# A change to a kernel

A Trainium2 kernel in raw Bass. Each change is traced through the code before it is run; then its result is given, and at the end why.

## The inputs

From the reference program:

~~~python
D_MODEL = 1024
BATCH = 1
SEQ = 1024
DEPTH = 2
DEC_BATCH = 8
DEC_SEQ = 8
PAST_LEN = 1024
PAGE_SIZE = 128
HEAD_DIM = 64
A_HEADS = 16
A_KV_HEADS = 4
A_GROUP = A_HEADS // A_KV_HEADS
A_WINDOW = 128
A_Q_W = A_HEADS * HEAD_DIM
A_KV_W = A_KV_HEADS * HEAD_DIM
A_QKV_WIDTH = A_Q_W + 2 * A_KV_W
B_SLOTS = 8
B_PATTERNS = ((128, 1), (512, 4), (2048, 16))
B_N_GROUPS = len(B_PATTERNS)
B_HEADS = B_N_GROUPS * B_SLOTS
B_MAX_WINDOW = max(w for w, _ in B_PATTERNS)
D_FF = -(-8 * D_MODEL // (3 * 256)) * 256
N_A_LAYERS = DEPTH // 2
N_B_LAYERS = DEPTH - N_A_LAYERS
BLOCK = 128
EPS = 1e-6
NEG = -1e30
kernel_name = 'yoco_swa_sink_dilated_decode_step'
_drawn_inputs = setup_inputs
def setup_inputs(seed: int = 0) -> dict:
    key = jax.random.key(seed)
    ks = jax.random.split(key, 18)
    wa = min(A_WINDOW, PAST_LEN)
    wb = min(B_MAX_WINDOW, PAST_LEN)
    def nrm(k, shape, scale=1.0):
        return scale * jax.random.normal(k, shape, jnp.float32)
    return {
        'x_prompt': nrm(ks[0], (BATCH, SEQ, D_MODEL)),
        'x_sample': nrm(ks[1], (DEC_BATCH, DEC_SEQ, D_MODEL)),
        'cache_a_k': nrm(ks[2], (N_A_LAYERS, DEC_BATCH, wa, A_KV_HEADS, HEAD_DIM)),
        'cache_a_v': nrm(ks[3], (N_A_LAYERS, DEC_BATCH, wa, A_KV_HEADS, HEAD_DIM)),
        'cache_b_k': nrm(ks[4], (DEC_BATCH, wb, B_SLOTS, HEAD_DIM)),
        'cache_b_v': nrm(ks[5], (DEC_BATCH, wb, B_SLOTS, HEAD_DIM)),
        'g_attn': 1.0 + nrm(ks[6], (DEPTH, D_MODEL), 0.05),
        'g_ffn': 1.0 + nrm(ks[7], (DEPTH, D_MODEL), 0.05),
        'w_qkv_a': nrm(ks[8], (N_A_LAYERS, D_MODEL, A_QKV_WIDTH), D_MODEL ** -0.5),
        'sinks_a': nrm(ks[9], (N_A_LAYERS, A_HEADS), 0.5),
        'w_o_a': nrm(ks[10], (N_A_LAYERS, A_Q_W, D_MODEL), A_Q_W ** -0.5),
        'g_kv': 1.0 + nrm(ks[11], (D_MODEL,), 0.05),
        'w_kv_s': nrm(ks[12], (D_MODEL, 2 * B_SLOTS * HEAD_DIM), D_MODEL ** -0.5),
        'w_q_b': nrm(ks[13], (N_B_LAYERS, D_MODEL, B_HEADS * HEAD_DIM), D_MODEL ** -0.5),
        'w_o_b': nrm(ks[14], (N_B_LAYERS, B_SLOTS * HEAD_DIM, D_MODEL), (B_SLOTS * HEAD_DIM) ** -0.5),
        'w_gate_up': nrm(ks[15], (DEPTH, D_MODEL, 2 * D_FF), D_MODEL ** -0.5),
        'w_down': nrm(ks[16], (DEPTH, D_FF, D_MODEL), D_FF ** -0.5),
        'g_final': 1.0 + nrm(ks[17], (D_MODEL,), 0.05),
    }
def setup_inputs(seed=0):
    import zlib
    import numpy as np
    out = dict(_drawn_inputs(seed))
    spreads = {}
    factors = {}
    for name, (base, spread) in spreads.items():
        noise = np.random.default_rng([zlib.crc32(name.encode()), seed]).standard_normal(out[name].shape)
        drawn = base * np.exp(spread * noise) if base else spread * noise
        out[name] = __import__('jax').numpy.asarray(drawn.astype(out[name].dtype))
    for name, factor in factors.items():
        out[name] = (out[name] * factor).astype(out[name].dtype)
    return out
~~~

## The kernel

This version passes the check below. Parts that the changes do not touch are left out, as marked.

~~~python
import numpy as np
import concourse.bass as bass
from concourse import mybir
from concourse.alu_op_type import AluOpType as ALU
F32 = mybir.dt.float32
F32R = mybir.dt.float32r
ACT = mybir.ActivationFunctionType
P = 128
DM = 1024
SEQ = 1024
NEWB, NEWT = 8, 8
NEW = NEWB * NEWT
TOK = SEQ + NEW
KT = DM // P
HD = 64
A_HEADS, A_KV, A_GRP = 16, 4, 4
B_SLOTS = 8
PATTERNS = ((128, 1), (512, 4), (2048, 16))
NG = len(PATTERNS)
# ... lines 20 to 27 left out
MT = -(-TOK // P)
# ... lines 29 to 46 left out
        self.first, self.groups, self.count, self.depth, self.order = {}, {}, {}, {}, []
# ... lines 48 to 59 left out
        at = self.order.index(name) + 1
# ... lines 61 to 64 left out
def program(nc, t):
    from contextlib import ExitStack
    ctx = ExitStack()
    with ctx:
        base = [16512]
        def at(name, shape, off, dt=F32):
            return nc.alloc_sbuf_tensor_at(name, shape, dt, offset=off)
        def take(nbytes):
            off = base[0]
# ... lines 74 to 78 left out
        XH = at("XH", [P, KT * TOK + 64], o_xh, F32R)
# ... lines 80 to 84 left out
        IDN = at("IDN", [P, P], take(512))
# ... lines 86 to 93 left out
        SM = at("SM", [P, 96], take(384))
        R = base[0]
        assert R + 80000 <= 229344, R
        HH = at("HH", [P, FCH[0] * TOK], R, F32R)
        HL = at("HL", [P, FCH[0] * TOK], R + FCH[0] * W4, F32R)
        GT = at("GT", [P, TOK], R + 52224)
        HT = at("HT", [P, TOK], R + 56576)
        SQ = at("SQ", [P, 2, TOK], R + 60928)
        RB = at("RB", [P, TOK], R + 71680)
        SQS = at("SQS", [P, MT * P], R + 76032)
        YT = at("YT", [P, KT, TOK], R)
        QA = at("QA", [P, 8 * SEQ], R)
        KA = at("KA", [P, 2 * TOK], R + 32768)
        VA = at("VA", [P, MT, 256], R + 41472)
# ... lines 108 to 114 stand in the diff
        KCA = at("KCA", [P, NEWB, 2, P], R)
        VCA = at("VCA", [P, NEWB, 256], R + 8192)
        PSA = at("PSA", [P, NEWB, 192], R + 16384)
        PTA = at("PTA", [P, NEWB, P], R + 22528)
        PTN = at("PTN", [P, NEWB, P], R + 26624)
        TSA = at("TSA", [P, P + 120], R + 30720)
        QB = at("QB", [P, 12 * SEQ], R)
        KB = at("KB", [P, 4 * SEQ], R + 49152)
        QNB = at("QNB", [P, 12, NEW], R + 65536)
        KNB = at("KNB", [P, 4, NEW], R + 68608)
        VNB = at("VNB", [P, 512], R + 69632)
        VST = at("VST", [P, MT, 512], R)
        VG = [at("VG0", [P, 8, 512], o_xh), at("VG1", [P, 8, 512], o_xh + 16384)]
        KP = [at("KP4", [P, 4 * SEQ], o_xl), at("KP16", [P, 4 * SEQ], o_xl + 16384)]
        TAB = [at("TAB1", [P, 8, 256], o_raw), at("TAB4", [P, 8, 256], R), at("TAB16", [P, 8, P], R + 8192)]
        UST = [at("UST0", [P, UROW], o_xh + 32768), at("UST1", [P, UROW], o_xl + 32768)]
        KC = at("KC", [P, 2, 4, KEPT], R + 12288)
        VC = at("VC", [P, 2, 6, 512], R + 36864)
        SQN = at("SQN", [P, NG, 4, 32], o_xl)
        TSB = at("TSB", [P, R16 + R4 + R1], o_xl + 1536)
        TSN = at("TSN", [P, NG, NEW], R + 79872)
        TSW = at("TSW", [P, NG, 120], o_xl + 6144)
# ... lines 137 to 139 left out
        OS = at("OS", [P, P], o_xl + 34400)
        PNB = at("PNB", [P, KEPT + NEW], o_xl + 23968)
        MG = [at("MG0", [P, NG, UROW], o_xl + 27296), at("MG1", [P, NG, UROW], R)]
# ... lines 143 to 149 stand in the diff
            turn mg0 mg1 m_min m_d m_w m_sum m_c m_add m_om m_tr m_hi m_lo rows_out copies""".split()
        S = {n: ctx.enter_context(nc.semaphore("s_" + n)) for n in names}
        xin = [ctx.enter_context(nc.semaphore(f"s_xin{k}")) for k in range(KT)]
        block = ctx.enter_context(nc.Block())
        ds = bass.ds
        def bank_parts(j):
            return ((PS[:, 3 * j:3 * j + 2, 0:384], 0, 768), (PS[:, 3 * j + 2:3 * j + 3, 0:CH[2][1]], 768, CH[2][1]))
        def like(ap, j_cols):
            return ap.rearrange("p (c n) -> p c n", c=2 if j_cols == 768 else 1)
        def loop(eng, lo, hi, body):
            if hi - lo == 1:
                body(lo)
            elif hi > lo:
                with eng.Fori(lo, hi, 1) as i:
                    body(i)
        def groups_done(eng, name):
            for j in range(2):
                eng.wait_ge(S[f"free{j}"], PLAN.groups[name] + PLAN.count[name] // 2)
        def keys_of(b):
            w = t["bk_in"]
            w = w[b] if isinstance(b, int) else w[ds(b, 1)].rearrange("b f k -> (b f) k")
# ... lines 171 to 181 left out
        def store_u(sp, body0, dst, g, lo=0, hi=4):
            def body(b):
                for h in range(2):
                    sp.wait_ge(S[f"onorm{h}"], 8 + body0 + b + 1)
                    d = dst[b, h] if isinstance(b, int) else dst[ds(b, 1), h]
                    if g == 2:
                        for r in range(2):
                            dd = d[r] if isinstance(b, int) else d[:, r].rearrange("b i d -> (b i) d")
                            sp.dma_start(dd, UST[h][64 * r:64 * r + 64, :]).then_inc(S[f"ust{h}"], 16)
                    else:
                        dd = d if isinstance(b, int) else d.rearrange("b p d -> (b p) d")
                        sp.dma_start(dd, UST[h][:]).then_inc(S[f"ust{h}"], 16)
            loop(sp, lo, hi, body)
        def store_q(n, j, r):
            q = QB[:, n * SEQ:(n + 1) * SEQ].rearrange("p (r i) -> p r i", r=r)
            for c, w in ((0, 384), (1, 384), (2, 256)):
                src = PS[:, 3 * j + c, 0:w].rearrange("p (i r) -> p r i", r=r)
                rb = RB[:, 384 * c:384 * c + w].rearrange("p (i r) -> p r i", r=r)
                nc.vector.tensor_tensor(q[:, :, 384 * c // r:(384 * c + w) // r], src, rb, ALU.mult)
            nc.vector.tensor_tensor(QNB[:, n, :], PS[:, 3 * j + 2, 256:320], RB[:, SEQ:TOK], ALU.mult).then_inc(S[f"free{j}"], 1)
        def widths_b(g):
            if g == 0:
                return lambda u, first: P if first and u < 4 else 256
            if g == 1:
                return lambda u, first: P if u < 4 else 256
            return lambda u, first: P
        def v_phase(eng, s, which, dst, is_act):
            for m in range(0 if is_act else 1, MT, 2):
# ... lines 210 to 213 left out
                if is_act:
                    nc.scalar.activation(dst(m), PS[:, m % 6, 0:256], ACT.Copy, scale=RST[:, m:m + 1]).then_inc(S["vev_act"], 1)
                else:
                    nc.vector.tensor_scalar(dst(m), PS[:, m % 6, 0:256], RST[:, m:m + 1], None, ALU.mult).then_inc(S["vev_dve"], 1)
# ... lines 218 to 222 left out
        def _(sp):
            def slab(s, j, nk, src):
# ... lines 225 to 227 left out
                sp.dma_start(RAW[:, j, 0:nk * P], src).then_inc(S[f"raw{j}"], 16)
            def slabs(name, w, skip=0):
                s0, n, nk = PLAN.first[name], PLAN.count[name], PLAN.depth[name]
                def pair(i):
                    for j in range(2):
                        src = w[2 * i + j] if isinstance(i, int) else w[ds(2 * i + j, 1)].rearrange("a p n -> (a p) n")
                        slab(s0 + 2 * i + j, j, nk, src)
                loop(sp, skip, n // 2, pair)
# ... lines 236 to 239 left out
            sp.dma_start(IDN[:], t["ident"]).then_inc(S["const"], 16)
            slabs("vA", t["w_vA"])
            sp.wait_ge(S["sqs"], KT)
# ... lines 243 to 249 stand in the diff
            sp.dma_start(TSA[:], t["tabSA"]).then_inc(S["tsa"], 16)
            sp.dma_start(SINKS[:, 0:1], t["sinkS"]).then_inc(S["tsa"], 16)
            slabs("oA", t["w_oA"])
# ... lines 253 to 258 left out
            slabs("qB", t["w_qB"])
            sp.wait_ge(S["wl"], PLAN.end("qB"))
            sp.dma_start(TAB[0][:], t["tabB1"]).then_inc(S["tab1"], 16)
            sp.wait_ge(S["slab"], PLAN.end("qB"))
            sp.wait_ge(S["vst_out"], 32)
            vrow = t["bv"]
            sp.dma_start(VG[0][:], vrow[0:SEQ].rearrange("(n p) d -> p n d", p=P)).then_inc(S["vg0"], 16)
            v4 = vrow[0:SEQ].rearrange("(c p r) d -> r p c d", r=4, p=P)
            for r in range(4):
# ... lines 268 to 274 stand in the diff
            sp.wait_ge(S["pv"], 64 + 32)
            v16 = vrow[0:SEQ].rearrange("(i n r) d -> r i n d", r=2, n=8)
# ... lines 277 to 283 stand in the diff
            sp.dma_start(VC[:, 1], values_of(1)).then_inc(S["vc1"], 16)
            sp.dma_start(TSB[:], t["tabSB"]).then_inc(S["tsb"], 16)
# ... lines 286 to 296 stand in the diff
            def merge_load(b, j):
                src = t["u"][:, ds(b * P, P), :].rearrange("g p d -> p g d")
                sp.dma_start(MG[j][:], src).then_inc(S[f"mg{j}"], 16)
# ... lines 300 to 330 left out
        def _(pool):
# ... lines 332 to 335 left out
            def scale(name, gain, lo=0, hi=None):
# ... lines 337 to 343 left out
                        nc.gpsimd.tensor_tensor(w, w, g, ALU.mult).then_inc(S["scaled"], 1)
                loop(pool, lo, n // 2 if hi is None else hi, pair)
# ... lines 346 to 364 stand in the diff
            pool.wait_ge(S["vev_act"], 5)
            pool.wait_ge(S["vev_dve"], 4)
# ... lines 367 to 377 stand in the diff
            scale("vB", 2)
            scale("qB", 3, 0, 1)
            groups_done(pool, "kB")
            pool.dma_start(t["bkT"], KB[:]).then_inc(S["rows_out"], 16)
            pool.dma_start(t["bkN"], KNB[:]).then_inc(S["rows_out"], 16)
            pool.wait_ge(S["vev_act"], 15)
            pool.wait_ge(S["vev_dve"], 12)
# ... lines 385 to 416 stand in the diff
                if not first:
                    pool.wait_ge(S["sb_s"], b)
                if merged is not None:
                    pool.wait_ge(S["m_om"], merged)
                for kk in range(2):
                    src = QNB[64 * kk:64 * kk + 64, :, ds(b * NEWT, NEWT)]
                    dst = SQN[64 * kk:64 * kk + 64, :, :, 8 * kk:8 * kk + 8].rearrange("p g a n -> p (g a) n")
                    nc.gpsimd.tensor_copy(dst, src).then_inc(S["sb_stage"], 1)
            def merge(b, j, staged):
                pool.wait_ge(S["sb_stage"], 2 * staged)
                pool.wait_ge(S["m_c"], b + 1)
                c = SM[:, 64:88].unsqueeze(2).to_broadcast([P, 24, HD])
                for g in range(NG):
# ... lines 430 to 458 left out
        def _(act):
            def split_hi(name, x, j):
# ... lines 461 to 467 left out
                nc.scalar.copy(WH[:, j, 0:nk * P], RAW[:, j, 0:nk * P]).then_inc(S["wh"], 1)
# ... lines 469 to 483 left out
            def squares(norm, k, j):
# ... lines 485 to 487 left out
                nc.scalar.activation(SQ[:, j, :], XT[:, ds(k * TOK, TOK)], ACT.Square).then_inc(S["sq"], 1)
            def high(k):
                nc.scalar.copy(XH[:, ds(k * TOK, TOK)], XT[:, ds(k * TOK, TOK)]).then_inc(S["xh"], 1)
# ... lines 491 to 517 left out
            def attention(units0, n_bodies, peel, widths, finish):
                def exp_unit(i, u, w):
                    U = units0 + 8 * i + u
                    act.wait_ge(S["ttr"], U + 1)
                    for kk in range(2):
                        h = 2 * u + kk
                        ins = nc.scalar.activation(SB[:, u % 4, kk, 0:w], SB[:, u % 4, kk, 0:w], ACT.Exp,
                                                   bias=SM[:, h:h + 1], scale=-1.0, accum_out=SM[:, 16 + h:17 + h])
                    ins.then_inc(S["exp"], 1)
                def evac(i, u, w):
                    U = units0 + 8 * i + u
                    act.wait_ge(S["tr"], U + 1)
                    if not (isinstance(U, int) and U < 2):
                        act.wait_ge(S["pv"], U - 1)
                    nc.scalar.copy(PT[:, 1, 0:2 * w], PS[:, 3, 0:2 * w]).then_inc(S["pev1"], 1)
                def body(i, prev, cur=True, first=False, prev_first=False):
                    for st in range(8):
                        if cur:
                            exp_unit(i, st, widths(st, first))
                        v = (st - LAG) % 8
                        if v % 2 == 1 and (st >= LAG and cur):
                            evac(i, v, widths(v, first))
                        if v % 2 == 1 and st < LAG and prev is not None:
                            evac(prev, v, widths(v, prev_first))
                        if finish:
                            finish(i, prev, st, cur)
                body(0, None, first=True)
                if peel:
                    body(1, 0, prev_first=True)
                loop(act, 1 + peel, n_bodies, lambda i: body(i, i - 1))
                body(n_bodies, n_bodies - 1, cur=False)
            def finish_a(i, prev, st, cur):
                def es(b, h):
                    act.wait_ge(S["dsink"], 2 * b + h + 1)
                    nc.scalar.activation(SM[:, 48 + 8 * h:56 + 8 * h], SM[:, 32 + 8 * h:40 + 8 * h], ACT.Exp).then_inc(S["esink"], 1)
                def hi(b, h):
                    act.wait_ge(S["otr"], 2 * b + h + 1)
                    dst = XH[:, 0:KT * TOK].rearrange("p (k n) -> p k n", k=KT)[:, 4 * h:4 * h + 4, ds(b * P, P)]
                    nc.scalar.copy(dst, PS[:, 6 + h, :].rearrange("p (k n) -> p k n", k=4)).then_inc(S["ohi"], 1)
                if st == 4 and cur:
                    es(i, 0)
                if st == 0 and prev is not None:
                    es(prev, 1)
                if st == 2 and prev is not None:
                    hi(prev, 0)
                if st == 6 and prev is not None:
                    hi(prev, 1)
            act.wait_ge(S["slab"], PLAN.end("qA"))
            attention(0, 8, 1, lambda u, first: P if first else 256, finish_a)
# ... lines 567 to 572 left out
            for q in range(2):
                act.wait_ge(S["sa_tr"], q + 1)
                nc.scalar.copy(PTA[:, 4 * q:4 * q + 4, :], PS[:, 2 + q, :].rearrange("p (b n) -> p b n", b=4)).then_inc(S["sa_evA"], 1)
            for a in range(2):
                act.wait_ge(S["sa_pv"], a + 1)
                for kk in range(2):
                    src = PS[64 * kk:64 * kk + 64, 6 + a, :].rearrange("p (b k g i) -> p k g b i", b=8, k=2, g=4)[:, kk]
                    dst = XH[64 * kk:64 * kk + 64, 0:KT * TOK].rearrange("p (k n) -> p k n", k=KT)[:, 4 * a:4 * a + 4, SEQ:TOK]
                    nc.scalar.copy(dst.rearrange("p g (b i) -> p g b i", b=8), src).then_inc(S["sa_out"], 1)
# ... lines 582 to 591 left out
            act.wait_ge(S["pv"], 64)
# ... lines 593 to 597 left out
            def ffn(l):
                for c, nf in enumerate(FCH):
                    h0, fill0 = PLAN_H[l][c], PLAN.groups[f"gu{l}{c}"]
                    def evac_gu(i, j, s, h0=h0, fill0=fill0):
# ... lines 602 to 604 left out
                        else:
                            act.wait_ge(S["free1"], fill0 + i + 1)
                            nc.scalar.copy(HH[:, ds(i * TOK, TOK)], HT[:]).then_inc(S["hh"], 1)
# ... lines 608 to 627 left out
            act.wait_ge(S["slab"], PLAN.end("qB"))
# ... lines 629 to 637 left out
            def sample_keys(b):
# ... lines 639 to 641 left out
                nc.scalar.copy(PTS[:, 0:4, :], PS[:, 5, :].rearrange("p (c n) -> p c n", c=4)).then_inc(S["sb_evA"], 1)
            def sample_out(b):
# ... lines 644 to 646 left out
                nc.scalar.copy(OS[:], PS[:, 7, 0:P]).then_inc(S["sb_os"], 1)
                act.wait_ge(S["sb_otr"], b + 1)
                for kk in range(2):
                    src = PS[64 * kk:64 * kk + 64, 2, 0:P].rearrange("p (a n) -> p a n", a=4)[:, :, 8 * kk:8 * kk + 8]
                    dst = XH[64 * kk:64 * kk + 64, 0:4 * TOK].rearrange("p (k n) -> p k n", k=4)[:, :, ds(SEQ + b * NEWT, NEWT)]
                    nc.scalar.copy(dst, src).then_inc(S["sb_oh"], 1)
            def merge_out(b):
                act.wait_ge(S["m_tr"], b + 1)
                dst = XH[:, 0:4 * TOK].rearrange("p (k n) -> p k n", k=4)[:, :, ds(b * P, P)]
                nc.scalar.copy(dst, PS[:, 0, :].rearrange("p (k n) -> p k n", k=4)).then_inc(S["m_hi"], 1)
# ... lines 657 to 687 left out
        def _(dve):
# ... lines 689 to 710 left out
            def low(x, k, j=None):
                dve.wait_ge(S["xh"], KT * x + k + 1)
                nc.vector.tensor_tensor(XL[:, ds(k * TOK, TOK)], XT[:, ds(k * TOK, TOK)],
                                        XH[:, ds(k * TOK, TOK)].bitcast(F32), ALU.subtract).then_inc(S["xn"], 1)
# ... lines 715 to 742 left out
            def evac_kA(i, j, s):
                dve.wait_ge(S["slab"], s + 1)
                times_rms(KA[:, j * TOK:j * TOK + 768], j, 0, 768)
                times_rms(KA[:, j * TOK + 768:(j + 1) * TOK], j, 768, 320).then_inc(S[f"free{j}"], 1)
# ... lines 747 to 750 left out
            def evac_rows(dst, new):
                def evac(i, j, s):
# ... lines 753 to 756 left out
                    times_rms(new[:, ds(n, 1), :].rearrange("p a n -> p (a n)"), j, SEQ, NEW).then_inc(S[f"free{j}"], 1)
                return evac
            t_phase("qA", evac_rows(QA, QNA), prefetch=False)
            def attention(units0, n_bodies, peel, widths, table, loaded, init, stats, stats_read, norm, extra):
                first_of_all = lambda i: i == 0 and units0 in (0, 64)
                def scores(i, u, w):
                    U = units0 + 8 * i + u
                    dve.wait_ge(S["score"], U + 1)
                    if not (isinstance(U, int) and U < 4):
                        dve.wait_ge(S["tr"], U - 3)
                    if u % 4 == 0 and not (isinstance(i, int) and first_of_all(i)):
                        dve.wait_ge(*stats_read(i, u // 4))
                    dve.wait_ge(S[loaded], 16)
                    dve.sem_inc(S["turn"], 1)
# ... lines 771 to 777 stand in the diff
                    U = units0 + 8 * i + u
                    dve.wait_ge(S["tr"], U + 1)
                    if not (isinstance(U, int) and U < 2):
                        dve.wait_ge(S["pv"], U - 1)
                    nc.vector.tensor_copy(PT[:, 0, 0:2 * w], PS[:, 2, 0:2 * w]).then_inc(S["pev0"], 1)
                def body(i, prev, cur=True, first=False, prev_first=False):
                    for st in range(8):
                        if cur:
                            scores(i, st, widths(st, first))
                        v = (st - LAG) % 8
                        if v % 2 == 0 and st >= LAG and cur:
                            evac(i, v, widths(v, first))
                        if v % 2 == 0 and st < LAG and prev is not None:
                            evac(prev, v, widths(v, prev_first))
                        if st == LAG + 4 and cur:
                            stats(i, 0)
                        if st == LAG and prev is not None:
                            stats(prev, 1)
                        if st == PV_LAG + 3 - 8 and prev is not None:
                            norm(prev, 0)
                        if st == PV_LAG + 7 - 8 and prev is not None:
                            norm(prev, 1)
                        if extra:
                            extra(i, prev, st, cur)
# ... lines 802 to 806 left out
            def stats_a(b, h):
                dve.wait_ge(S["esink"], 2 * b + h + 1)
                lo = 8 * h
                nc.vector.tensor_tensor(SM[:, 64 + lo:72 + lo], SM[:, 16 + lo:24 + lo], SM[:, 48 + lo:56 + lo], ALU.add).then_inc(S["rl"], 1)
                dve.wait_ge(S["rl"], 4 * b + 2 * h + 1)
                nc.vector.reciprocal(SM[:, 80 + lo:88 + lo], SM[:, 64 + lo:72 + lo]).then_inc(S["rl"], 1)
            def norm_a(b, h):
                lo = 8 * h
                dve.wait_ge(S["rl"], 4 * b + 2 * h + 2)
                dve.wait_ge(S["pv"], 8 * b + 4 * h + 4)
                if not (isinstance(b, int) and b == 0):
                    dve.wait_ge(S["otr"], 2 * b + h - 1)
                nc.vector.tensor_tensor(OSB[:, h, :].rearrange("p (a d) -> p a d", a=8),
                                        PS[:, 4 + h, :].rearrange("p (a d) -> p a d", a=8),
                                        SM[:, 80 + lo:88 + lo].unsqueeze(2).to_broadcast([P, 8, HD]),
                                        ALU.mult).then_inc(S[f"onorm{h}"], 1)
            def extra_a(i, prev, st, cur):
                def dsink(b, h):
                    lo = 8 * h
                    dve.wait_ge(S["ttr"], 8 * b + 4 * h + 4)
                    nc.vector.tensor_tensor(SM[:, 32 + lo:40 + lo], SM[:, lo:lo + 8], NSINK[:, lo:lo + 8],
                                            ALU.subtract).then_inc(S["dsink"], 1)
                def lo_part(b, h):
                    dve.wait_ge(S["ohi"], 2 * b + h + 1)
                    xl = XL[:, 0:KT * TOK].rearrange("p (k n) -> p k n", k=KT)[:, 4 * h:4 * h + 4, ds(b * P, P)]
                    xh = XH[:, 0:KT * TOK].rearrange("p (k n) -> p k n", k=KT)[:, 4 * h:4 * h + 4, ds(b * P, P)]
                    nc.vector.tensor_tensor(xl, PS[:, 6 + h, :].rearrange("p (k n) -> p k n", k=4),
                                            xh.bitcast(F32), ALU.subtract).then_inc(S["olo"], 1)
                if st == 3 and cur:
                    dsink(i, 0)
                if st == 7 and cur:
                    dsink(i, 1)
                if st == 3 and prev is not None:
# ... lines 840 to 845 left out
            dve.wait_ge(S["slab"], PLAN.end("qA"))
            attention(0, 8, 1, lambda u, first: P if first else 256,
                      lambda u, kk, w: TABA[:, 2 * u + kk, 256 - w:256], "tabA", lambda h: NSINK[:, h:h + 1], stats_a,
                      lambda i, h: (S["rl"], 4 * i - 2 + 2 * h), norm_a, extra_a)
# ... lines 850 to 856 stand in the diff
            for b in range(NEWB):
                dve.wait_ge(S["sa_s"], b + 1)
# ... lines 859 to 876 left out
            for a in range(2):
                for kk in range(2):
                    dve.wait_ge(S["sa_out"], 2 * a + kk + 1)
                    src = PS[64 * kk:64 * kk + 64, 6 + a, :].rearrange("p (b k g i) -> p k g b i", b=8, k=2, g=4)[:, kk]
                    xh, xl = (X[64 * kk:64 * kk + 64, 0:KT * TOK].rearrange("p (k n) -> p k n", k=KT)[:, 4 * a:4 * a + 4, SEQ:TOK]
                              .rearrange("p g (b i) -> p g b i", b=8) for X in (XH, XL))
                    nc.vector.tensor_tensor(xl, src, xh.bitcast(F32), ALU.subtract).then_inc(S["sa_outlo"], 1)
# ... lines 884 to 909 left out
            dve.wait_ge(S["pv"], 64)
# ... lines 911 to 960 left out
            def stats_b(g):
                def stats(b, h):
                    n = 4 * g + b
                    dve.wait_ge(S["exp"], 64 + 8 * n + 4 * h + 4)
# ... lines 965 to 967 left out
                    nc.vector.tensor_copy(UST[h][:, 520:528], SM[:, 16 + 8 * h:24 + 8 * h]).then_inc(S["stat"], 1)
                return stats
            def norm_b(g):
                def norm(b, h):
                    dve.wait_ge(S["pv"], 64 + 32 * g + 8 * b + 4 * h + 4)
                    nc.vector.tensor_copy(UST[h][:, 0:512], PS[:, 4 + h, :]).then_inc(S[f"onorm{h}"], 1)
                return norm
            dve.wait_ge(S["slab"], PLAN.end("qB"))
# ... lines 976 to 983 left out
            def sample(b, j):
                nc.vector.tensor_copy(TSN[:], TSW[:, :, ds(56 - 8 * b, NEW)]).then_inc(S["sb_tab"], 1)
# ... lines 986 to 1001 left out
            def weights(b, j):
# ... lines 1003 to 1023 left out
                nc.vector.tensor_tensor(SM[:, 64:88].rearrange("p (g h) -> p g h", g=NG),
                                        SM[:, 40:64].rearrange("p (g h) -> p g h", g=NG),
                                        SM[:, 16:24].unsqueeze(1).to_broadcast([P, NG, 8]), ALU.mult).then_inc(S["m_c"], 1)
            def sums(b, j):
# ... lines 1028 to 1039 left out
                rl = SM[:, 9:10]
                nc.vector.tensor_scalar(PNB[:, 0:256], q[:, 0:256], rl, None, ALU.mult)
                nc.vector.tensor_scalar(PNB[:, 256:768], q[:, 512:1024], rl, None, ALU.mult)
                nc.vector.tensor_scalar(PNB[:, 768:832], q[:, 1152:1216], rl, None, ALU.mult).then_inc(S["sb_p"], 1)
# ... lines 1044 to 1049 left out
            def sample_out(b):
                for kk in range(2):
                    dve.wait_ge(S["sb_oh"], 2 * b + kk + 1)
                    src = PS[64 * kk:64 * kk + 64, 2, 0:P].rearrange("p (a n) -> p a n", a=4)[:, :, 8 * kk:8 * kk + 8]
                    hi, lo = (XH[64 * kk:64 * kk + 64, z * TOK:(z + 4) * TOK].rearrange("p (k n) -> p k n", k=4)[:, :, ds(SEQ + b * NEWT, NEWT)]
                              for z in (0, 4))
                    nc.vector.tensor_tensor(lo, src, hi.bitcast(F32), ALU.subtract).then_inc(S["sb_ol"], 1)
# ... lines 1057 to 1091 left out
        def _(pe):
            mm = nc.tensor.matmul
# ... lines 1094 to 1117 left out
            def sums(norm, columns=False):
                pe.wait_ge(S["sqs"], KT * (norm + 1))
                for c, (a, w) in enumerate(CH):
                    if c == 2:
                        pe.wait_ge(S["std"], PLAN_S[norm] + 1)
                    mm(PS[:, 6 + c % 2, 0:w], ONES[:], SQS[:, a:a + w], start=True, stop=True).then_inc(S["sums"], 1)
# ... lines 1124 to 1152 left out
            pe.wait_ge(S["ones"], 1)
            pe.wait_ge(S["pad"], 1)
            t_phase("kA", XHT, XLT, xn_ready(0), 0, True)
# ... lines 1156 to 1169 stand in the diff
                    U = units0 + 8 * i + u
                    pe.wait_ge(S["exp"], U + 1)
                    if not (isinstance(U, int) and U < 2):
                        pe.wait_ge(S[f"pev{u % 2}"], units0 // 2 + 4 * i + u // 2)
                    for kk in range(2):
                        for c in range(w // P):
                            ins = nc.tensor.transpose(PS[:, 2 + u % 2, kk * w + c * P:kk * w + (c + 1) * P],
                                                      SB[:, u % 4, kk, c * P:(c + 1) * P], IDN[:])
                    ins.then_inc(S["tr"], 1)
                def pv(i, u, w, first):
                    pe.wait_ge(S[f"pev{u % 2}"], units0 // 2 + 4 * i + u // 2 + 1)
                    if u % 4 == 0 and not (isinstance(i, int) and units0 + i == 0):
                        pe.wait_ge(S[f"onorm{u // 4}"], units0 // 8 + i)
                    for kk in range(2):
                        o = (2 * (u % 4) + kk) * HD
                        for c in range(w // P):
                            ins = mm(PS[:, 4 + u // 4, o:o + HD], PT[:, u % 2, kk * w + c * P:kk * w + (c + 1) * P],
                                     values(i, u, kk, c, w, first), start=(c == 0), stop=(c == w // P - 1))
                    ins.then_inc(S["pv"], 1)
                def body(i, prev, cur=True, first=False, prev_first=False):
                    for st in range(8):
                        if cur:
                            scores(i, st, widths(st, first), first)
                        for lag, what in ((LAG, transposes), (PV_LAG, pv)):
                            v = (st - lag) % 8
                            own = st >= lag
                            if own and not cur or not own and prev is None:
                                continue
                            b, f = (i, first) if own else (prev, prev_first)
                            if what is pv:
                                if loaded and first and v == 0:
                                    loaded()
                                pv(b, v, widths(v, f), f)
                            else:
                                transposes(b, v, widths(v, f))
# ... lines 1205 to 1213 stand in the diff
                    pe.wait_ge(S[f"onorm{h}"], b + 1)
                    if not (isinstance(b, int) and b == 0):
                        pe.wait_ge(S["olo"], 2 * b + h - 1)
                    for c in range(4):
                        ins = nc.tensor.transpose(PS[:, 6 + h, c * P:(c + 1) * P], OSB[:, h, c * P:(c + 1) * P], IDN[:])
                    ins.then_inc(S["otr"], 1)
                if st == 1 and prev is not None:
# ... lines 1221 to 1236 stand in the diff
                if b >= 2:
                    pe.wait_ge(S["sa_ttr"], 2 * b - 2)
                for a in range(2):
                    for kk in range(2):
                        r, o = slice(64 * kk, 64 * kk + 64), 32 * (2 * a + kk)
                        q = QNS[r, a, b, :]
                        mm(PS[o:o + 32, b % 2, 0:P], q, KCA[r, b, a, :], start=True, stop=True)
                        ins = mm(PS[o:o + 32, b % 2, P:192], q, KA[r, a * TOK + SEQ:(a + 1) * TOK], start=True, stop=True)
                ins.then_inc(S["sa_s"], 1)
            pe.wait_ge(S["sa_p"], 3)
            for q in range(2):
                for b in range(4):
                    ins = nc.tensor.transpose(PS[:, 2 + q, b * P:(b + 1) * P], PSA[:, 4 * q + b, 0:P], IDN[:])
# ... lines 1250 to 1256 left out
            pe.wait_ge(S["olo"], 16)
# ... lines 1258 to 1272 left out
            t_phase("kB", XHT, XLT, xn_ready(2), 2, True)
            for q in range(2):
                v_phase(PLAN.first["vB"] + 2 * q, 1 + q, "kB")
# ... lines 1276 to 1284 stand in the diff
                    elif g == 1:
# ... lines 1286 to 1292 stand in the diff
                    p, h = u % 4, u // 4
                    if g == 0:
                        m = 0 if first and h == 0 else 2 * i - 1 + h + c
                    elif g == 1:
                        m = 2 * i + c
# ... lines 1298 to 1309 stand in the diff
                pe.wait_ge(S[f"kc{j}"], 16 * raw_count(b, j))
                if not (isinstance(b, int) and b == 0):
                    pe.wait_ge(S["sb_ttr"], 4 * b)
                for p in range(4):
                    o = slice(32 * p, 32 * p + 32)
                    mm(PS[o, 3, 0:512], SQN[:, 2, p, :], KC[:, j, p, 0:512], start=True, stop=True)
                    mm(PS[o, 4, 0:512], SQN[:, 1, p, :], KC[:, j, p, 256:768], start=True, stop=True)
                    k1 = KC[:, j, p, 256:768].rearrange("p (c n) -> p c n", c=2)[:, :, 192:256]
                    mm(PS[o, 1, 0:P].rearrange("p (c n) -> p c n", c=2), SQN[:, 0, p, :], k1, start=True, stop=True)
                    for g in range(NG):
                        c0 = P + g * NEW
                        ins = mm(PS[o, 1, c0:c0 + NEW], SQN[:, g, p, :], KNB[:, p, :], start=True, stop=True)
# ... lines 1322 to 1329 left out
            def sample_values(b, j, first=False):
# ... lines 1331 to 1339 left out
                nc.tensor.transpose(PS[0:NEW, 6, 256:384], PNB[:, KEPT:KEPT + NEW], IDN[:]).then_inc(S["sb_tr"], 1)
# ... lines 1341 to 1359 left out
                nc.tensor.transpose(PS[:, 2, 0:P], OS[:], IDN[:]).then_inc(S["sb_otr"], 1)
            pe.wait_ge(S["onorm0"], 8 + 12)
            pe.wait_ge(S["onorm1"], 8 + 12)
# ... lines 1363 to 1406 left out
    row = np.arange(P)
# ... lines 1408 to 1419 left out
    for g, keys in ((2, ko[0:512]), (1, ko[256:768]), (0, np.concatenate([ko[448:512], ko[704:768]]))):
# ... lines 1421 to 1495 left out
~~~

## The check

Each version is built for the chip and then run in the instruction-level simulator with its race detector on. The run must end, and the outputs must be finite and agree with the reference within bounds. A version can fail by a data race, a semaphore race, a deadlock, NaN or inf, wrong values, a read of memory that it has not written, or a refusal by the build. The simulator fills memory that was never written with NaN and refuses most reads of bytes that still belong to an earlier tile. The race detector takes semaphore waits and drains, with what follows from them, as order. Queue order serves between TensorE's matmuls and transposes, except in the row-tile case below; on another engine it does not order a compute instruction's write after an earlier compute instruction's read, whatever the distance. It also counts as data races, when nothing orders them, two engines on one PSUM bank and 32-partition quadrant, reads included; two matmuls from different row tiles of one tiling mode into one bank and quadrant; and two Pool instructions in which different Q7 cores both read or both write the same 16 partitions, the cores being counted from each operand's start partition. A wait on an engine's compute instruction covers its earlier compute instructions. Most reads of SBUF or PSUM bytes last written under another tensor's name are refused, padding included.

## Change 1, to the kernel above

~~~diff
--- before.py
+++ after.py
@@ -108,7 +108,6 @@
         TABA = at("TABA", [P, 16, 256], R + 50688)
         QNA = at("QNA", [P, 8, NEW], R + 67072)
         QNS = at("QNS", [P, 2, NEWB, 32], R + 69120)
-        STG = at("STG", [P, 16, P], R + 71680)
         SB = at("SB", [P, 4, 2, 256], o_wh)
         PT = at("PT", [P, 2, 512], o_wl)
         OSB = at("OSB", [P, 2, 512], o_wl + 4096)
@@ -143,7 +142,7 @@
         PS = ctx.enter_context(nc.psum_tensor("PS", [P, 8, 512], F32))
         names = """raw0 raw1 wh wl slab free0 free1 vps vev_act vev_dve const ones gain pad
             sq sqs sums std rb eps xh xn silu gt yg yp yt yout scaled hh hx
-            stage clear score ttr exp tr pev0 pev1 pv dsink esink rl stat onorm0 onorm1 otr ohi olo
+            score ttr exp tr pev0 pev1 pv dsink esink rl stat onorm0 onorm1 otr ohi olo
             tabA nsink tab1 tab4 tab16 kperm vnew vst_out vg0 vg1 ust0 ust1
             cA tsa sa_q sa_s sa_ttr sa_exp sa_es sa_p sa_tr sa_evA sa_evD sa_pv sa_out sa_outlo
             kc0 kc1 vc0 vc1 tsb sb_tab sb_stage sb_zero sb_s sb_ttr sb_exp sb_p sb_tr sb_evA sb_evD sb_pv sb_os sb_otr sb_oh sb_ol
@@ -243,7 +242,7 @@
             sp.dma_start(TABA[:], t["tabA"]).then_inc(S["tabA"], 16)
             sp.dma_start(SINK[:], t["sinks"]).then_inc(S["tabA"], 16)
             slabs("qA", t["w_qA"])
-            sp.wait_ge(S["stage"], 64)
+            sp.wait_ge(S["score"], 64)
             for a in range(2):
                 sp.dma_start(KCA[:, :, a, :], t["ak_in"].rearrange("b (a p) k -> a p b k", a=2)[a]).then_inc(S["cA"], 16)
             sp.dma_start(VCA[:], t["av_in"].rearrange("b k d -> k b d")).then_inc(S["cA"], 16)
@@ -268,7 +267,7 @@
                 sp.dma_start(VG[1][:, 2 * r:2 * r + 2, :], v4[r]).then_inc(S["vg1"], 16)
             u0 = t["u"][0].rearrange("(b h p) d -> b h p d", h=2, p=P)
             store_u(sp, 0, u0, 0, 0, 3)
-            sp.wait_ge(S["stage"], 64 + 32)
+            sp.wait_ge(S["score"], 64 + 32)
             sp.dma_start(TAB[1][:], t["tabB4"]).then_inc(S["tab4"], 16)
             sp.dma_start(TAB[2][:], t["tabB16"]).then_inc(S["tab16"], 16)
             store_u(sp, 0, u0, 0, 3, 4)
@@ -277,7 +276,6 @@
             for r in range(2):
                 sp.dma_start(VG[0][64 * r:64 * r + 64, :, :], v16[r]).then_inc(S["vg0"], 16)
             store_u(sp, 4, t["u"][1].rearrange("(h p b) d -> b h p d", h=2, b=4), 1)
-            sp.wait_ge(S["stage"], 64 + 64)
             sp.wait_ge(S["score"], 64 + 64)
             sp.wait_ge(S["rows_out"], 80)
             sp.dma_start(KC[:, 0], keys_of(0)).then_inc(S["kc0"], 16)
@@ -286,11 +284,10 @@
             sp.dma_start(TSW[:], t["tabSW"]).then_inc(S["tsb"], 16)
             u2 = t["u"][2].rearrange("(i b h r) d -> b h r i d", r=2, h=2, b=4)
             store_u(sp, 8, u2, 2, 0, 3)
-            sp.wait_ge(S["stage"], 64 + 96)
+            sp.wait_ge(S["score"], 64 + 96)
             sp.dma_start(KC[:, 1], keys_of(1)).then_inc(S["kc1"], 16)
             sp.dma_start(VC[:, 0], values_of(0)).then_inc(S["vc0"], 16)
             store_u(sp, 8, u2, 2, 3, 4)
-            sp.wait_ge(S["score"], 64 + 96)
             sp.wait_ge(S["ttr"], 64 + 96)
             sp.wait_ge(S["ust0"], 16 * 16)
             sp.wait_ge(S["ust1"], 16 * 16)
@@ -346,19 +343,6 @@
             scale("kA", 0)
             scale("vA", 0)
             scale("qA", 0, 0, 1)
-            def stage(src, u):
-                for kk in range(2):
-                    r = slice(64 * kk, 64 * kk + 64)
-                    ins = nc.gpsimd.tensor_copy(STG[r, 2 * u + kk, :], src[r])
-                ins.then_inc(S["stage"], 1)
-            def clear_stage(n):
-                nc.gpsimd.memset(STG[:], 0.0).then_inc(S["clear"], 1)
-                pool.wait_ge(S["clear"], n)
-            def stage_a(i, first=False):
-                for u in range(8):
-                    if not first:
-                        pool.wait_ge(S["score"], 8 * i + u - 7)
-                    stage(QA[:, ds(u * SEQ + i * P, P)], u)
             groups_done(pool, "kA")
             ka = KA[:].rearrange("p (a n) -> p a n", a=2)
             pool.dma_start(t["akT"], ka[:, :, SEQ - P:TOK]).then_inc(S["rows_out"], 16)
@@ -367,11 +351,6 @@
             pool.dma_start(t["avN"][0:P], VA[:, 7, :]).then_inc(S["rows_out"], 16)
             pool.dma_start(t["avN"][P:P + NEW], VA[0:NEW, 8, :]).then_inc(S["rows_out"], 16)
             scale("qA", 0, 1)
-            groups_done(pool, "qA")
-            clear_stage(1)
-            stage_a(0, True)
-            loop(pool, 1, 8, stage_a)
-            pool.wait_ge(S["stage"], 64)
             for c in range(len(FCH)):
                 scale(f"gu0{c}", 1)
             scale("kB", 2)
@@ -385,32 +364,15 @@
             pool.dma_start(t["bv"][0:SEQ].rearrange("(n p) d -> p n d", p=P), VST[:, 0:8, :]).then_inc(S["vst_out"], 16)
             pool.dma_start(t["bv"][SEQ:TOK], VST[0:NEW, 8, :]).then_inc(S["vst_out"], 16)
             scale("qB", 3, 1)
-            groups_done(pool, "qB")
-            clear_stage(2)
-            def stage_b(g, i):
-                for u in range(8):
-                    pool.wait_ge(S["score"], 64 + 32 * g + 8 * i + u - 7)
-                    stage(QB[:, ds((4 * g + u % 4) * SEQ + (2 * i + u // 4) * P, P)], u)
             def reorder(p, x):
                 r = PATTERNS[1 + x][1]
-                nc.gpsimd.tensor_copy(KP[x][:, ds(p * SEQ, SEQ)].rearrange("p (r i) -> p r i", r=r),
-                                      KB[:, ds(p * SEQ, SEQ)].rearrange("p (i r) -> p r i", r=r)).then_inc(S["kperm"], 1)
-            def stage_keys(i, first=False):
-                for u in range(8):
-                    if not first:
-                        pool.wait_ge(S["score"], 64 + 8 * i + u - 7)
-                    stage(QB[:, ds((u % 4) * SEQ + (2 * i + u // 4) * P, P)], u)
-                    if u % 4 == 3:
-                        x = u // 4
-                        pool.wait_ge(S["stage"], 64 + 8 * i + u + 1)
-                        reorder(i, x)
-                        pool.wait_ge(S["kperm"], 2 * i + x + 1)
+                nc.gpsimd.tensor_copy(KP[x][:, p * SEQ:(p + 1) * SEQ].rearrange("p (r i) -> p r i", r=r),
+                                      KB[:, p * SEQ:(p + 1) * SEQ].rearrange("p (i r) -> p r i", r=r)).then_inc(S["kperm"], 1)
             pool.wait_ge(S["slab"], PLAN.end("qB"))
-            stage_keys(0, True)
-            loop(pool, 1, 4, stage_keys)
-            for g in range(1, NG):
-                loop(pool, 0, 4, lambda i: stage_b(g, i))
-            pool.wait_ge(S["stage"], 64 + 96)
+            for x in range(2):
+                for p in range(4):
+                    reorder(p, x)
+            pool.wait_ge(S["score"], 64 + 88)
             nc.gpsimd.memset(SQN[:], 0.0).then_inc(S["sb_zero"], 1)
             pool.wait_ge(S["sb_zero"], 1)
             def sample(b, first, merged=None):
@@ -771,7 +733,7 @@
                     for kk in range(2):
                         h = 2 * u + kk
                         ins = nc.vector.tensor_tensor_reduce(
-                            out=SB[:, u % 4, kk, 0:w], in0=PS[:, u % 2, kk * w:(kk + 1) * w], in1=table(u, kk, w),
+                            out=SB[:, u % 4, kk, 0:w], in0=PS[:, kk, 256 * (u % 2):256 * (u % 2) + w], in1=table(u, kk, w),
                             scale=-SCALE, scalar=init(h), op0=ALU.add, op1=ALU.min, accum_out=SM[:, h:h + 1])
                     ins.then_inc(S["ttr"], 1)
                 def evac(i, u, w):
@@ -850,7 +812,6 @@
             dve.wait_ge(S["tsa"], 32)
             nc.vector.tensor_scalar(SINKS[:, 1:2], SINKS[:, 0:1], -1.0, None, ALU.mult).then_inc(S["nsink"], 1)
             dve.wait_ge(S["nsink"], 2)
-            dve.wait_ge(S["stage"], 64)
             for a in range(2):
                 nc.vector.tensor_copy(QNS[:, a].rearrange("p b (g i) -> p b g i", g=4),
                                       QNA[:, 4 * a:4 * a + 4, :].rearrange("p g (b i) -> p b g i", b=NEWB)).then_inc(S["sa_q"], 1)
@@ -1156,14 +1117,13 @@
             v_phase(PLAN.first["vA"], 0, "kA")
             v_read(1)
             t_phase("qA", XHT, XLT, None)
-            def attention(units0, n_bodies, peel, widths, keys, values, finish, loaded=None):
+            def attention(units0, n_bodies, widths, queries, keys, values, finish, loaded=None):
                 def scores(i, u, w, first):
                     U = units0 + 8 * i + u
-                    pe.wait_ge(S["stage"], U + 1)
                     if not (isinstance(U, int) and U < 2):
                         pe.wait_ge(S["ttr"], U - 1)
                     for kk in range(2):
-                        ins = mm(PS[:, u % 2, kk * w:(kk + 1) * w], STG[:, 2 * u + kk, :], keys(i, u, w, first),
+                        ins = mm(PS[:, kk, 256 * (u % 2):256 * (u % 2) + w], queries(kk, i, u), keys(kk, i, u, w, first),
                                  start=True, stop=True)
                     ins.then_inc(S["score"], 1)
                 def transposes(i, u, w):
@@ -1205,9 +1165,8 @@
                         if finish:
                             finish(i, prev, st, cur)
                 body(0, None, first=True)
-                if peel:
-                    body(1, 0, prev_first=True)
-                loop(pe, 1 + peel, n_bodies, lambda i: body(i, i - 1))
+                for i in range(1, n_bodies):
+                    body(i, i - 1, prev_first=i == 1)
                 body(n_bodies, n_bodies - 1, cur=False)
             def finish_a(i, prev, st, cur):
                 def otr(b, h):
@@ -1221,16 +1180,18 @@
                     otr(prev, 0)
                 if st == 5 and prev is not None:
                     otr(prev, 1)
-            def keys_a(i, u, w, first):
-                a = u // 4
-                return KA[:, ds(a * TOK + (0 if first else (i - 1) * P), w)]
+            def half(kk):
+                return slice(64 * kk, 64 * kk + 64)
+            def queries_a(kk, i, u):
+                return QA[half(kk), u * SEQ + i * P:u * SEQ + (i + 1) * P]
+            def keys_a(kk, i, u, w, first):
+                k0 = u // 4 * TOK + (0 if first else (i - 1) * P)
+                return KA[half(kk), k0:k0 + w]
             def values_a(i, u, kk, c, w, first):
-                a = u // 4
-                m = 0 if first else i - 1 + c
-                d = (2 * a + kk) * HD
-                return VA[:, ds(m, 1), d:d + HD].rearrange("p m d -> p (m d)")
+                d = (2 * (u // 4) + kk) * HD
+                return VA[:, 0 if first else i - 1 + c, d:d + HD]
             groups_done(pe, "qA")
-            attention(0, 8, 1, lambda u, first: P if first else 256, keys_a, values_a, finish_a)
+            attention(0, 8, lambda u, first: P if first else 256, queries_a, keys_a, values_a, finish_a)
             pe.wait_ge(S["cA"], 48)
             pe.wait_ge(S["sa_q"], 2)
             for b in range(NEWB):
@@ -1276,9 +1237,14 @@
             v_read(3)
             t_phase("qB", XHT, XLT, None)
             groups_done(pe, "qB")
+            def queries_b(g):
+                def queries(kk, i, u):
+                    q0 = (4 * g + u % 4) * SEQ + (2 * i + u // 4) * P
+                    return QB[half(kk), q0:q0 + P]
+                return queries
             def keys_b(g):
                 src = KB if g == 0 else KP[g - 1]
-                def keys(i, u, w, first):
+                def keys(kk, i, u, w, first):
                     p, h = u % 4, u // 4
                     if g == 0:
                         off = 0 if first and h == 0 else (2 * i - 1 + h) * P
@@ -1286,7 +1252,7 @@
                         off = 2 * i * P
                     else:
                         off = (2 * i + h) * P
-                    return src[:, ds(p * SEQ + off, w)]
+                    return src[half(kk), p * SEQ + off:p * SEQ + off + w]
                 return keys
             def values_b(g):
                 def values(i, u, kk, c, w, first):
@@ -1298,12 +1264,12 @@
                     else:
                         m = 2 * i + h
                     d = (2 * p + kk) * HD
-                    return VG[g % 2][:, ds(m, 1), d:d + HD].rearrange("p m d -> p (m d)")
+                    return VG[g % 2][:, m, d:d + HD]
                 return values
             for g in range(NG):
                 if g:
-                    pe.wait_ge(S["kperm"], 8)
-                attention(64 + 32 * g, 4, int(g == 0), widths_b(g), keys_b(g), values_b(g), None,
+                    pe.wait_ge(S["kperm"], 4 * g)
+                attention(64 + 32 * g, 4, widths_b(g), queries_b(g), keys_b(g), values_b(g), None,
                           lambda: pe.wait_ge(S[f"vg{g % 2}"], (16, 64, 48)[g]))
             def sample_scores(b, j):
                 pe.wait_ge(S["sb_stage"], 2 * b + 2)
~~~

### Trace

1. The hunks, in order.
- Buffers: `STG` (R+71680, 8192 bytes) goes.
- Names: `stage` and `clear` go.
- SP: the wait `stage` 64 becomes `score` 64 before KCA/VCA. `stage` 96 becomes `score` 96 before TAB4/TAB16. `stage` 128 is dropped beside `score` 128. `stage` 160 becomes `score` 160 before KC[:,1] and VC[:,0], and the later duplicate goes.
- Pool: staging of QA and QB goes. `reorder` now runs as x=0, p=0..3 and then x=1, p=0..3. The SQN memset waits `score` 152.
- DVE: `in0` moves from bank u%2 to bank kk, columns 256*(u%2) onward. The `stage` wait before QNS goes.
- PE: scores take 64-partition halves of QA/QB and KA/KB/KP, and write bank kk, columns 256*(u%2) onward. Loops over i are unrolled. `kperm` 8 becomes 4*g.

2. Score operands. `QA[half(kk), ...]` is 64 partitions by 128 columns, and `KA[half(kk), k0:k0+w]` is 64 by w. Both start at partition 0 or at 64, so K=64 and the tiles sit at rows 0 and 64. Output is 128 partitions by w, at most 256 columns. For u odd the columns are 256..511, inside the 512-column bank. The old zero padding made the other half contribute zero, so the sums are the same products. Legal and equal in value.

3. Row tiles. Do two row tiles meet in one bank? kk=0 (rows 0-63) writes bank 0 only, and kk=1 (rows 64-127) writes bank 1 only, for every u. The new layout keeps them apart. This closes on `PS[:, kk, 256 * (u % 2):256 * (u % 2) + w]`.

4. PE against DVE on those banks. PE, unit U:
`if not (isinstance(U, int) and U < 2): pe.wait_ge(S["ttr"], U - 1)`.
DVE, unit U: `dve.wait_ge(S["score"], U + 1)`, then two reductions reading banks 0 and 1, then `ttr` + 1.
First trips: scores(0) writes bank 0 columns 0..127 and bank 1 columns 0..127, and `score` becomes 1. DVE may start reading both. PE scores(1) has no `ttr` wait. It writes bank 0 and bank 1, columns 256..383, on all four quadrants.
Columns are disjoint, yet bank and quadrant are the same. The Trainium skill's PSUM page says a TensorE write and a VectorE read on one bank × quadrant collide even at disjoint columns.

5. Does anything else order ttr(0) and scores(1)? The removed `stage` wait did not come from DVE. `turn` is incremented before the reductions of its own unit, so it cannot signal their end, and the fully printed PE `scores` has no wait on it. In the PE body, `scores(i, st, ...)` comes first in each step. Transposes of unit st-LAG follow, waiting `exp`.
With a LAG of 1 or more, scores(1) precedes transposes(0), so no `exp` result orders it. LAG's value is in left-out lines, but the branches `st < LAG and prev is not None` for evacuation have a use only for LAG ≥ 1. Nothing printed orders the pair.

6. Middle trip, U=20: PE waits `ttr` 19, which means units 0..18 are done. DVE unit 19 needs `score` 20 and reads banks 0 and 1, while PE scores(20) writes both. Transposes already issued are for unit 19-LAG at most, so `exp` covers no unit 19. Last trip of the part, U=63: wait `ttr` 62 covers units 0..61, and DVE unit 62 is open while PE writes unit 63. Before the change, unit 62 read bank 0 and unit 63 wrote bank 1, which was the reason a wait two units back sufficed. Now it does not. This is a PSUM bank conflict from the first two units onward.

7. QA overwritten by KCA/VCA/PSA. SP waits `score` 64, that is, all of part A's score matmuls, the last readers of QA. In the printed code QA has no other reader now. Closed by `sp.wait_ge(S["score"], 64)`.

8. QNS without the `stage` wait. QNA was written by DVE in the qA phase, with `free` increments. PE's `groups_done(pe, "qA")` precedes every `score`, and DVE waited on `score` in attention. The copy therefore sees ordered data. Closed.

9. TAB4/TAB16 at R..R+12288 cover QB rows n=0..2 (4096 bytes each), which are group 0's queries. SP waits `score` 96, the end of group 0's scores. Closed.

10. `kperm` order. Group 1 uses KP[0]: four reorders, wait 4. Group 2 uses KP[1]: wait 8. A wait on the Pool's fourth reorder covers the earlier ones, so PE's reads are ordered.
What of KB's overwriting, though? VC starts at R+36864 and VC[:,1] is 12288 bytes further, at R+49152, exactly KB's start. SP issues `VC[:, 1]` after `score` 128. Score 128 implies `kperm` ≥ 4 only. The x=1 reorders (`kperm` 5..8) read KB, and the printed SP waits (`score`, `rows_out`, `pv` 96, stores of earlier units) do not cover them. Formerly `kperm` 8 stood before group 1. This is a second unordered pair, a read of KB by Pool against a DMA write, though the reorders would usually be finished by then in time.

11. KC[:,0] at R+12288..24576 holds QB rows 3..5, groups 0 and 1, read by `score` 128. KC[:,1] and VC[:,0] span R+24576..49152, rows 6..11, and wait `score` 160. Closed.

12. SQN memset at o_xl, under KP4's first bytes: KP[0] is read by group 1, ending at `score` 128, and the wait is 152. Closed. The later `score` value also cannot deadlock, since to reach it PE needs nothing from Pool past `kperm` 8, which comes before that wait.

13. Deadlock by removed staging: PE scores need `free` and `ttr` only, and Pool's `scale("gu00", 1)` simply starts earlier. Its raw-slab waits are in left-out lines. The printed lines show no cycle.

14. Weighing. The bank conflict of steps 4 to 6 is met first, at units 0 and 1 of part A. It does not depend on a rare schedule, because score(1) follows score(0) directly on PE while DVE starts on `score` 1. The KB overwrite is later. Values would be right if accesses did not collide, so the forecast is a data race, in the form of a PSUM bank conflict between the TensorE score write and the VectorE reduction read.

Verdict before the run: it fails with a data race (chance of passing: 4 in 100).

### Result

The version failed with a data race.

~~~text
PsumBankConflict: PSUM bank conflict (core 0): DVE READ(PS) and the earlier PE WRITE(PS) both use PSUM bank 0, partitions 0-31, and nothing orders them: the earlier instruction is PE instruction #951 and engine DVE is only synchronized with PE instructions through #950.
Prior Instruction I-6848 :  PE Matmult out=[dt.float32@PS_set+256:[[4096, 128], [1, 128]]] in=[dt.float32@KA_74_set:[[2176, 64], [1, 128]], dt.float32@QA_73_set+1024:[[8192, 64], [1, 128]]] start_tensor_calc=True stop_tensor_calc=True tile_size=(64, 128) tile_position=(0, 0) 
Current Instruction I-3292 : DVE TENSOR_TENSOR_REDUCE_ADD_MIN out=[dt.float32@SB_79_set:[[2048, 128], [1, 128]], dt.float32@SM_64_set:[[96, 128], [1, 1]]] in=[dt.float32@PS_set:[[4096, 128], [1, 128]], dt.float32@TABA_76_set+128:[[4096, 128], [1, 128]], dt.float32@NSINK_59_set:[[16, 128], [1, 1]], -0.125] isa_opcode=174 verify=True op_name=TENSOR_TENSOR_REDUCE_ADD_MIN rd1_en=True subdim=0 shape=CustomDveShape.TTSS imm2=0.0 row=1 perf_max=0 stateful=False 
Prior Instruction Traceback:
  File
~~~

## Trying a fix

Steps 4 to 6: PE #951 is unit 1's kk=0 score at `PS`+256, DVE the unit 0 read of bank 0, ordered only through #950. PE must wait for `ttr` U, keeping row tiles in separate banks. Step 10's `KB` overwrite needs `kperm` 8 on SP.

~~~diff
--- before.py
+++ after.py
@@ -280,4 +280,5 @@
             sp.wait_ge(S["rows_out"], 80)
             sp.dma_start(KC[:, 0], keys_of(0)).then_inc(S["kc0"], 16)
+            sp.wait_ge(S["kperm"], 8)
             sp.dma_start(VC[:, 1], values_of(1)).then_inc(S["vc1"], 16)
             sp.dma_start(TSB[:], t["tabSB"]).then_inc(S["tsb"], 16)
@@ -1121,6 +1122,6 @@
                 def scores(i, u, w, first):
                     U = units0 + 8 * i + u
-                    if not (isinstance(U, int) and U < 2):
-                        pe.wait_ge(S["ttr"], U - 1)
+                    if not (isinstance(U, int) and U < 1):
+                        pe.wait_ge(S["ttr"], U)
                     for kk in range(2):
                         ins = mm(PS[:, kk, 256 * (u % 2):256 * (u % 2) + w], queries(kk, i, u), keys(kk, i, u, w, first),
~~~

`ttr` U covers every reduction through unit U-1, so PE and DVE alternate on banks 0 and 1. DVE reaches unit U-1 with PE work of earlier steps only, so no cycle shows in the printed lines. Pool reaches `kperm` 8 needing nothing from the waiting SP, which closes the `KB` overwrite. Left-out lines and another ordering formerly supplied by `stage` remain the risk. Chance of passing: 80 in 100.

The patched version passed the check.

The run confirms that waiting for `ttr` U orders the score banks and leaves no reported deadlock; the patched version was not run on a chip. The patch cures the fault and keeps the separate row-tile banks, giving up the overlap of one unit's score matmuls with the previous unit's reductions. Going back to bank `u % 2` on both PE and DVE would put the two row tiles of a unit into one bank with only queue order between them. No run tested the `kperm` wait alone.

## Why change 1 failed

The rule, in the message and on the Trainium skill's PSUM page, is bank × quadrant, whatever the columns. Before the change, the alternation of banks by `u % 2` made the two-unit distance of the `ttr` guard sufficient.

The fault is real on a chip wherever the two accesses overlap in time: that page measured such collisions as a hardware error, with mostly wrong data for the colliding reader and less of it for smaller footprints.

The trace in hindsight. The forecast was right. Steps 4 and 5 decided it. Step 13 says too much with "PE scores need `free` and `ttr` only": before the scores of groups 1 and 2 PE also waits `kperm` 4 and 8, which Pool reaches without waiting for those scores. Step 6's later trips follow from the same guard, but the failing run stopped before them. Step 5 took LAG ≥ 1 from the form of the branches, and step 13 rested partly on left-out lines; the failing run settles step 5's pair only, and the passing run shows no deadlock in the patched version.

Step 10's second fault holds against the printed code, though no run reported it. The patched version does not have it, since SP there waits `kperm` 8 before the `VC[:, 1]` load.

To carry over. When score outputs are regrouped so that row tiles keep separate banks, check also that consecutive units still use different banks, or different quadrants, wherever the guard lets TensorE run one unit ahead of the VectorE reader; disjoint columns of one bank and quadrant do not separate them.
